# A change to a kernel

A Trainium2 kernel in raw Bass. Each change is traced through the code before it is run; then its result is given, and at the end why.

## The inputs

From the reference program:

~~~python
D_MODEL = 1024
BATCH = 1
SEQ = 256
DEPTH = 2
POOL_GROUPS = 4
POOL_GROUP_DIM = 128
POOL_WIDTH = POOL_GROUPS * POOL_GROUP_DIM
POOL_WINDOWS = (2, 4, 8, 16)
LRU_HEADS = 10
LRU_HEAD_DIM = 128
LRU_WIDTH = LRU_HEADS * LRU_HEAD_DIM
CONV_WIDTH = 4
LRU_C = 8.0
D_FF = 2816
EPS = 1e-6
IN_WIDTH = POOL_WIDTH + 2 * LRU_WIDTH + 2 * D_MODEL
GRID_W = 64
CTX_LEN = 256
N_MIXERS = 2
RMS_EPS = 1e-6
RW_HEAD = 64
RW_WIDTH = D_MODEL
RW_HEADS = RW_WIDTH // RW_HEAD
W_LORA = 64
A_LORA = 64
RW_IN_COLS = 4 * RW_WIDTH + 2 * (W_LORA + A_LORA)
RW_MIX_COLS = 3 * RW_WIDTH + 2 * (W_LORA + A_LORA)
GN_EPS = 64e-5
DA_HEADS = 8
DA_HEAD = 64
DA_VHEAD = 2 * DA_HEAD
DA_QW = DA_HEADS * 2 * DA_HEAD
DA_VW = DA_HEADS * DA_VHEAD
DA_GW = DA_VW
DA_IN_COLS = 2 * DA_QW + DA_VW + DA_GW
SUBLN_EPS = 1e-5
ROPE_THETA = 10000.0
ROPE_FREQS = DA_HEAD // 4
Q_BLOCK = 128
N_A = (DEPTH + 1) // 2
N_B = DEPTH // 2
_drawn_inputs = setup_inputs
def setup_inputs(seed=0):
    out = dict(first_inputs(seed))
    for name, value in second_inputs(seed + 1).items():
        if name != "x":
            out[name + "_2"] = value
    return out
def setup_inputs(seed=0):
    import zlib
    import numpy as np
    out = dict(_drawn_inputs(seed))
    spreads = {}
    factors = {'norm_ffn1': 4.375,
     'norm_mix': 3.768,
     'pool_b': 6.376,
     'conv_b': 3.109,
     'lru_b_a': 8.0,
     'lru_b_x': 8.0,
     'norm_ffn2': 5.512,
     'final_norm': 2.673,
     'norm_g_2': 6.323,
     'rw_w2_2': 64.0,
     'rw_a0_2': 6.805,
     'rw_a2_2': 7.511,
     'rw_ka_2': 2.861,
     'rw_gn_g_2': 64.0,
     'rw_gn_b_2': 64.0,
     'da_qn_2': 64.0,
     'da_kn_2': 64.0,
     'da_lam_2': 5.321,
     'da_subln_2': 64.0,
     'rw_kk_2': 8.0}
    for name, (base, spread) in spreads.items():
        noise = np.random.default_rng([zlib.crc32(name.encode()), seed]).standard_normal(out[name].shape)
        drawn = base * np.exp(spread * noise) if base else spread * noise
        out[name] = jnp.asarray(drawn.astype(out[name].dtype))
    for name, factor in factors.items():
        out[name] = (out[name] * factor).astype(out[name].dtype)
    return out
~~~

## The kernel

This version passes the check below. Parts that the changes do not touch are left out, as marked.

~~~python
import math
import numpy as np
import concourse.bass as bass
from concourse import mybir
F32 = mybir.dt.float32
ALU = mybir.AluOpType
ACT = mybir.ActivationFunctionType
AX_X = mybir.AxisListType.X
P = 128
D = 1024
DC = D // P
T = 256
# ... lines 13 to 18 left out
PAD = 16
LH = 10
CONV = 4
LRU_C = 8.0
SLOT_TILES = 16
RING = 5
BANKS = 8
def slots_of(tiles):
    return -(-tiles // (SLOT_TILES * RING)) * RING
FIRST_TILES = 2 * 3 * FC * DC + (PG + 2 * LH + 2 * DC) * DC + 2 * LH + PG + PG * DC + LH * DC + DC * DC
FIRST_SLOTS = slots_of(FIRST_TILES)
def columns(*sizes):
    at, n = {}, 0
    for name, size in sizes:
        at[name] = n
        n += size
    return at, n
P1, NP1 = columns(("norm_ffn1", DC), ("norm_mix", DC), ("norm_ffn2", DC), ("pool_b", PG), ("pool_scale", PG),
                  ("conv_w", CONV * LH), ("conv_b", LH), ("b_a", LH), ("b_x", LH))
HEAD = 64
PAIRS = D // (2 * HEAD)
LORA = 64
T2 = 2 * T
GN_EPS = 64e-5
DECAY = math.exp(-0.5)
CHUNK = 64
STEPS = T2 // CHUNK
LEVELS = 6
GROUPS = STEPS // 2
TURNS = PAIRS * GROUPS
U_BANKS = ((1, 256), (0, 256))
STACK_BANKS = (2, 5)
DA_HEADS = 8
GRID_W = 64
ROPE_FREQS = HEAD // 4
ROPE_THETA = 10000.0
SUBLN_EPS = 1e-5
LAM_INIT = 0.8 - 0.6 * math.exp(-0.3 * 1)
SCALE = HEAD ** -0.5
P2, NP2 = columns(("norm_g", 2 * DC), ("ada_b", 2 * 3 * DC), ("mu", 3 * DC + 2), ("w0", 2 * DC), ("a0", 2 * DC),
                  ("kk", DC), ("ka", DC), ("rk", DC), ("gn_g", DC), ("gn_b", DC), ("qn", 1), ("kn", 1), ("subln", 1))
MOD_CHUNKS = 4
MOD_TILES = 3 * DC // MOD_CHUNKS
SECOND_A_TILES = (4 * DC + 2) * DC
SECOND_B_TILES = DC * DC + 4 * DC * DC + DC * DC
SECOND_A_SLOTS, SECOND_B_SLOTS = slots_of(SECOND_A_TILES), slots_of(SECOND_B_TILES)
RING_AT_REST = RING + LAYERS * FIRST_SLOTS + SECOND_A_SLOTS
def constants():
    t = np.arange(T)
    inv = np.stack([1.0 / np.minimum(t + 1, w) for w in WINDOWS])
    i = np.arange(CHUNK)
    table = {
        "inv_count": np.broadcast_to(inv.reshape(1, -1), (P, PG * T)),
        "identity": np.eye(P),
        "same_head": np.kron(np.eye(2), np.ones((HEAD, HEAD))),
        "minus_earlier": np.tile(-1.0 * (i[:, None] < i[None, :]), (2, 1)),
        "one": np.tile(np.eye(CHUNK), (2, 1)),
        "writes_before": np.tile(np.concatenate([i[:, None] < i[None, :], i[:, None] <= i[None, :]], 1), (2, 1)),
    }
    for level in range(LEVELS):
        b = 1 << level
        below = (i[:, None] // (2 * b) == i[None, :] // (2 * b)) & (i[:, None] // b % 2 == 1) & (i[None, :] // b % 2 == 0)
        if level == 0:
            table["minus_below0"] = np.tile(-1.0 * below, (2, 1))
            table["minus_above0"] = np.tile(-1.0 * below.T, (2, 1))
        else:
            table[f"below{level}"] = np.tile(below | (i[:, None] == i[None, :]), (2, 1))
    f = np.arange(HEAD)
    freq = ROPE_THETA ** (-(f % ROPE_FREQS).astype(np.float32) / ROPE_FREQS)
    place = np.where((f // (2 * ROPE_FREQS) == 0)[:, None], (t // GRID_W)[None], (t % GRID_W)[None])
    angle = (place.astype(np.float32) * freq.astype(np.float32)[:, None]).astype(np.float32)
    turn = np.zeros((HEAD, HEAD))
    for m in range(HEAD):
        if f[m] // ROPE_FREQS % 2 == 0:
            turn[m + ROPE_FREQS, m] = -1.0
        else:
            turn[m - ROPE_FREQS, m] = 1.0
    table.update(rope_turn=np.kron(np.eye(2), turn), rope_cos=np.tile(np.cos(angle), (2, 1)),
                 rope_sin=np.tile(np.sin(angle), (2, 1)))
    return {k: np.asarray(v, np.float32) for k, v in table.items()}
# ... lines 99 to 113 stand in the diff
        self.names.append(name)
    def take_earlier(self, name, passed):
        by, n = self.taken_by[name]
        self.taken_by[name] = by, n - len(passed)
        for one in passed:
            by, n = self.taken_by[one]
            self.taken_by[one] = by, n + 1
    def close(self):
        if self.after is None:
# ... lines 123 to 143 stand in the diff
def first_order():
    o = Order(turns=LAYERS)
    def feed_forward(ffn):
        for j in range(FC):
            o.add((ffn, "a", j), "dve")
            if j == 0:
                o.add((ffn, "mean_square"), "act")
            o.add((ffn, "b", j), "dve")
            if j in MOD_AFTER:
                o.add(("mod", MOD_AFTER.index(j) + (0 if ffn == "ffn1" else 4)), "dve")
        for m in range(DC):
            o.add((ffn, "down", m), "dve")
    feed_forward("ffn1")
    for h in range(LH):
        o.add(("u_lru", h), "dve")
        if h == 0:
            o.add(("mix", "mean_square"), "act")
    for g in range(PG):
        o.add(("u_pool", g), "dve")
    for h in range(LH):
        o.add(("u_gelu", h), "dve")
    for h in range(LH):
        o.add(("gate_a", h), "act")
        o.add(("gate_x", h), "act")
    for m in range(2 * DC):
        o.add(("g_logit", m), "dve")
        if m < PG:
            o.add(("pool_mix", m), "dve")
    for name in ("pool_up", "lru_up", "w_out"):
        if name in MOD_BEFORE:
            o.add(("mod", 2 + MOD_BEFORE.index(name)), "dve")
        for m in range(DC):
            o.add((name, m), "dve")
    feed_forward("ffn2")
    return o.close()
FIRST = first_order()
FIRST_STEPS = 107
KK_AFTER = DC + 3
def second_a_order():
    o = Order(FIRST)
    o.add(("final", "mean_square"), "act")
    o.add(("rw", "mean_square"), "act")
    for m in (4 * DC, 4 * DC + 1, *range(4 * DC)):
        o.add(("rw_in", m), "act")
        if 0 <= m - KK_AFTER < PAIRS:
            o.add(("kk_sums", m - KK_AFTER), "act")
    return o.close()
SECOND_A = second_a_order()
PLACES = ("bk_turned", "middle", "v_turned", "kv", "end")
def scan_tiles(q, place):
    pair, g = divmod(q, GROUPS)
    inside, ahead, behind = 0 <= pair < PAIRS, pair + 1 < PAIRS, pair >= 1
    if place in ("bk_turned", "v_turned", "kv"):
        return [(place, q, "act")] if inside else []
    names = []
    if place == "middle":
        if q == 0:
            names += [("w", 1, 0, "act"), ("w", 1, 1, "act")]
        if g == 0 and pair >= -1 and ahead:
            names += [("kk_norm", pair + 1, "dve")]
        if g == 1 and inside:
            names += [("bonus", pair, "dve")]
        if g == 3 and behind:
            names += [("o_norm", pair - 1, "dve")]
    if place == "end":
        if g == 0 and pair >= -1 and ahead:
            names += [("a", pair + 1, 0, "act"), ("a", pair + 1, 1, "act")]
        if g == 1 and behind:
            names += [("o_mean", pair - 1, "dve")]
        if g == 2 and behind:
            names += [("o_var", pair - 1, "act")]
        if g == 3 and pair != -1 and pair + 2 < PAIRS:
            names += [("w", pair + 2, 0, "act"), ("w", pair + 2, 1, "act")]
# ... lines 217 to 236 stand in the diff
        o.add(item, "act")
        if i >= 1:
            o.add(("mean_square", i - 1), "act")
        if i >= 2:
            o.add(("turned", i - 2), "dve")
# ... lines 242 to 248 stand in the diff
    for i in range(HALVES):
        o.add(("scores", i, 0), "act")
        o.add(("scores", i, 1), "act")
        if i >= 1:
            o.add(("probs_turned", i - 1), "act")
        if i >= 2 and i % 2 == 0:
            o.add(("v_turned", i // 2), "act")
# ... lines 256 to 262 stand in the diff
            o.add(("o_sums", (i - 3) // 2), "act")
    for name in (("g", 2), ("probs_turned", HALVES - 1), ("g", 3), ("o", DA_HEADS - 1), ("g", 4), ("o_sums", DA_HEADS - 1),
                 ("g", 5), ("g", 6), ("o_scale", 0), ("o_scale", 1), ("g", 7), *(("o_scale", h) for h in range(2, DA_HEADS))):
        o.add(name, "dve" if name[0] in ("o", "o_scale") else "act")
    for m in range(DC):
        o.add(("da_out", m), "dve")
    for i in range(1, HALVES):
        behind = [("probs_turned", i - 1)] + ([("v_turned", i // 2)] if i % 2 == 0 else [])
        for name in behind:
            o.take_earlier(name, [("scores", i, 0), ("scores", i, 1)])
    return o.close()
SECOND_B = second_b_order()
class Semaphores:
    def __init__(self, nc):
        new = nc.alloc_semaphore
        self.slot_landed = [new(f"slot_landed_{r}") for r in range(RING)]
        self.bank_full = new("bank_full")
        self.slot_used = new("slot_used")
        self.loaded = new("loaded")
        self.stored = new("stored")
        self.tables_loaded = new("tables_loaded")
        self.tables_ready = new("tables_ready")
        self.dve_taken = new("dve_taken")
        self.act_taken = new("act_taken")
        self.dve_chain = new("dve_chain")
        self.x_scaled = new("x_scaled")
        self.x_squared = new("x_squared")
        self.gate_silu = new("gate_silu")
        self.hidden_written = new("hidden_written")
        self.conv_written = new("conv_written")
        self.gelu_done = new("gelu_done")
        self.lru_tanh_done = new("lru_tanh_done")
        self.lru_root_done = new("lru_root_done")
        self.lru_out_written = new("lru_out_written")
        self.g_done = new("g_done")
        self.pooled_written = new("pooled_written")
        self.y_written = new("y_written")
        self.log_done = new("log_done")
        self.c_silu = new("c_silu")
        self.mod_landed = [new(f"mod_landed_{b}") for b in range(2)]
        self.mod_product = new("mod_product")
        self.mod_summed = new("mod_summed")
        self.context_loaded = new("context_loaded")
        self.x_normed = new("x_normed")
        self.sq_ready = new("sq_ready")
        self.h_ready = new("h_ready")
        self.mixed = new("mixed")
        self.lora_in = new("lora_in")
        self.kk_squared = new("kk_squared")
        self.kk_rooted = new("kk_rooted")
        self.wa_ready = new("wa_ready")
        self.decays_summed = new("decays_summed")
        self.ends_taken = new("ends_taken")
        self.kk_inverse = new("kk_inverse")
        self.o_inverse = new("o_inverse")
        self.products_ready = new("products_ready")
        self.pool_chain = new("pool_chain")
        self.first_backward_ready = new("first_backward_ready")
        self.pair_ready = new("pair_ready")
        self.bonus_in = new("bonus_in")
        self.o_summed = new("o_summed")
        self.o_squared = new("o_squared")
        self.y_ready = new("y_ready")
        self.reversed_ready = new("reversed_ready")
        self.out_squared = new("out_squared")
        self.squared = new("squared")
        self.scaled = new("scaled")
        self.ctx_added = new("ctx_added")
        self.h_scaled = new("h_scaled")
        self.o_rooted = new("o_rooted")
        self.o_scales = new("o_scales")
        self.g_ready = new("g_ready")
        self.turned_in = new("turned_in")
        self.lam_in = new("lam_in")
        self.max_ready = new("max_ready")
        self.probs_ready = new("probs_ready")
        self.o_squared2 = new("o_squared2")
        self.attn_ready = new("attn_ready")
        self.first_gram_full = new("first_gram_full")
        self.stack_full = new("stack_full")
        self.gram_taken = new("gram_taken")
        self.inverse_begun = [new(f"inverse_begun_{b}") for b in range(2)]
        self.t_full = [new(f"t_full_{b}") for b in range(2)]
        self.t_masked = [new(f"t_masked_{b}") for b in range(2)]
        self.xy_full = [new(f"xy_full_{b}") for b in range(2)]
        self.xy_taken = [new(f"xy_taken_{b}") for b in range(2)]
        self.z_full = new("z_full")
        self.z_taken = new("z_taken")
        self.u_full = new("u_full")
# ... lines 352 to 355 left out
class Arena:
    def __init__(self, whole, at=0):
        self.whole, self.at = whole, at
        self.size = whole.shape[1]
# ... lines 360 to 371 left out
class Chain:
    def __init__(self, eng, sem):
        self.eng, self.sem, self.base, self.n = eng, sem, 0, 0
# ... lines 375 to 380 left out
class PeStream:
    def __init__(self, nc, pe, ring, psum, s):
        self.nc, self.pe, self.ring, self.psum, self.s = nc, pe, ring, psum, s
        self.to_release = 0
# ... lines 385 to 391 left out
    def bank(self, name, n=T):
        left = self.order.one_round_before(name, self.turn)
        if left is not None:
            self.pe.wait_ge(self.s.dve_taken if left[0] == "dve" else self.s.act_taken, left[1])
        return self.psum[:, self.order.bank(name), 0:n]
    def product(self, name, moving, n=T, ready=None, out=None, last=True):
        out = self.bank(name, n) if out is None else out
        for kc, rhs in enumerate(moving):
# ... lines 400 to 429 left out
def build(nc, weights, ada_in, x_in, p1_in, lam_in, const_in, ctx_in, p2_in, c_in, lora_in, lam_vec_in, out):
    s = Semaphores(nc)
    psum = nc.alloc_psum_tensor("psum", [P, BANKS, 512], F32)
    ring = nc.alloc_sbuf_tensor("ring", [P, RING, SLOT_TILES * P], F32)
# ... lines 434 to 576 left out
    with nc.Block() as block:
        @block.sync
        def _(sp):
# ... lines 580 to 595 left out
            for r in range(RING):
                if r == 0:
                    sp.wait_ge(s.act_taken, SCAN.taken(("bk_turned", TURNS - GROUPS - 1)))
                elif r == 1:
                    sp.wait_ge(s.act_taken, SCAN.taken(("bk_turned", TURNS - 1)))
                elif r == 2:
                    sp.wait_ge(s.act_taken, SCAN.taken(("v_turned", TURNS - 1)))
# ... lines 603 to 609 left out
            for m in range(DC):
                sp.wait_ge(s.dve_taken, SECOND_B.taken(("da_out", m)))
# ... lines 612 to 614 left out
        def _(pe):
# ... lines 616 to 682 left out
            st.start(SECOND_A)
            st.weights_from(LAYERS * FIRST_SLOTS // RING)
            st.all_banks_empty(SECOND_A)
# ... lines 686 to 697 left out
            for i, m in enumerate((4 * DC, 4 * DC + 1, *range(4 * DC))):
# ... lines 699 to 706 left out
            st.start(SCAN)
            st.all_banks_empty(SCAN)
# ... lines 709 to 789 left out
            def spread(out_, values):
                for c in range(4):
                    for h in range(2):
                        mm = mm_(out_[halves[h], c * P:(c + 1) * P], values[:, c, h:h + 1].to_broadcast([P, HEAD]), identity,
                                 start=True, stop=True)
                return mm
            def side(q, place):
                for name in scan_tiles(q, place):
# ... lines 798 to 800 left out
                    if kind == "kv":
                        pe.wait_ge(s.gram_taken, q + 1)
                        pe.wait_ge(s.act_taken, SCAN.taken(("v_turned", q)))
# ... lines 804 to 914 left out
            def rw_out(pieces):
                for kc, m in pieces:
                    pe.wait_ge(s.y_ready, kc + 1)
                    mm = sb.piece(psum[:, SECOND_B.bank(("rw_out", m)), :], gate[:, kc, :], kc == 0, False)
# ... lines 919 to 921 left out
            def some(n, pieces):
                part, pieces[:n] = pieces[:n], []
                rw_out(part)
# ... lines 925 to 943 left out
            pe.wait_ge(s.dve_taken, SCAN.taken(("o_norm", PAIRS - 1)))
            pe.wait_ge(s.act_taken, SCAN.taken(("o_var", PAIRS - 1)))
# ... lines 946 to 956 left out
            for m in range(DC):
                mm = sb.piece(psum[:, SECOND_B.bank(("rw_out", m)), :], gate[:, DC - 1, :], False, True)
# ... lines 959 to 992 left out
            for i, (kind, h) in enumerate(ITEMS):
# ... lines 994 to 1088 left out
            outs = [sb.bank(("da_out", m)) for m in range(4)]
# ... lines 1090 to 1097 left out
            for m in range(4, DC):
                sb.product(("da_out", m), [attn[:, h, :] for h in range(DA_HEADS)])
# ... lines 1100 to 1102 left out
        def _(act):
# ... lines 1104 to 1156 left out
            act.wait_ge(s.bank_full, SECOND_A.full(name))
            nc.scalar.activation(rms, psum[:, SECOND_A.bank(name), 0:T], ACT.Sqrt, bias=eps[:, 0:1]).then_inc(s.act_taken, 1)
# ... lines 1159 to 1163 left out
            act.wait_ge(s.bank_full, SECOND_A.full(name))
            nc.scalar.activation(norm_buf, psum[:, SECOND_A.bank(name), :], ACT.Sqrt, bias=eps[:, 0:1]).then_inc(s.act_taken, 1)
            for i, m in enumerate((4 * DC, 4 * DC + 1, *range(3 * DC))):
                act.wait_ge(s.bank_full, SECOND_A.full(("rw_in", m)))
                if i >= 2:
                    act.wait_ge(s.mixed, i - 1)
                nc.scalar.activation(shift_pad[:, i % 2, :, 1:T + 1],
                                     psum[:, SECOND_A.bank(("rw_in", m)), :].rearrange("p (s t) -> p s t", s=2),
                                     ACT.Copy).then_inc(s.act_taken, 1)
                n = m - KK_AFTER
                if 0 <= n < PAIRS:
                    name = ("kk_sums", n)
                    act.wait_ge(s.bank_full, SECOND_A.full(name))
                    nc.scalar.activation(kk_root[:, n, :, :],
                                         psum[:, SECOND_A.bank(name), 0:8].rearrange("p (c h) -> p c h", h=2),
# ... lines 1179 to 1184 left out
            act.wait_ge(s.act_taken, SECOND_A.taken(("kk_sums", PAIRS - 1)))
            nc.scalar.activation(kk_root, kk_root, ACT.Sqrt, bias=eps[:, 1:2]).then_inc(s.kk_rooted, 1)
            for i in range(2):
                act.wait_ge(s.mixed, i + 1)
                for d, rows in enumerate((slice(0, HEAD), slice(HEAD, P))):
                    nc.scalar.activation(lora_of[rows, i, d, :], lora_lo[rows, i, :],
                                         ACT.Copy if i else ACT.Tanh).then_inc(s.lora_in, 1)
            for m in range(3 * DC, 4 * DC):
                act.wait_ge(s.bank_full, SECOND_A.full(("rw_in", m)))
                nc.scalar.activation(gate[:, m - 3 * DC, :], psum[:, SECOND_A.bank(("rw_in", m)), :],
                                     ACT.Silu).then_inc(s.act_taken, 1)
            def scan_tile(*name):
                act.wait_ge(s.bank_full, SCAN.full(name))
                return psum[:, SCAN.bank(name), :]
# ... lines 1199 to 1206 left out
            def take_gates(kind, n):
# ... lines 1208 to 1217 left out
                act.wait_ge(s.act_taken, SCAN.taken((kind, n, 1)))
                nc.scalar.activation(dst, dst, ACT.Identity, scale=scale, bias=bias).then_inc(s.wa_ready, 1)
            def side_head(q):
# ... lines 1221 to 1230 left out
                if g == 2 and pair >= 1:
                    act.wait_ge(s.dve_taken, SCAN.taken(("o_mean", pair - 1)))
                    nc.scalar.activation(kk_sq, rkv[:, DC + pair - 1, :], ACT.Square).then_inc(s.o_squared, 1)
                if g == 3 and pair >= 1:
                    src = scan_tile("o_var", pair - 1)[:, 0:8].rearrange("p (c h) -> p c h", h=2)
                    if pair >= 2:
                        act.wait_ge(s.dve_taken, SCAN.taken(("o_norm", pair - 2)))
# ... lines 1238 to 1274 left out
            def take_u(k):
                q, jj = divmod(k, 2)
                act.wait_ge(s.u_full, k + 1)
                for h, (bank, at) in enumerate(U_BANKS):
# ... lines 1279 to 1326 left out
            for m in range(DC):
                act.wait_ge(s.ctx_added, m + 1)
                nc.scalar.activation(sq2[:, m, 0:T], xx[:, m, 0:T], ACT.Square).then_inc(s.out_squared, 1)
                act.wait_ge(s.dve_taken, SECOND_B.taken(("rw_out", m)))
# ... lines 1331 to 1347 left out
            for i, (kind, h) in enumerate(ITEMS):
# ... lines 1349 to 1409 left out
        def _(pool):
# ... lines 1411 to 1418 left out
            with pool.Fori(0, LAYERS) as lay:
                for m in range(3 * DC):
# ... lines 1421 to 1428 left out
                    for c in range(2):
                        step = ((lay * 3 * DC + m) * 2 + c) * 3
                        for n, (dst, a_, b_) in enumerate((
# ... lines 1432 to 1441 left out
            for q in range(-GROUPS, (PAIRS + 1) * GROUPS):
# ... lines 1443 to 1445 left out
                if g == 1:
# ... lines 1447 to 1450 left out
                    if ahead:
                        pool.wait_ge(s.dve_taken, SCAN.taken(("kk_norm", n)))
# ... lines 1453 to 1455 left out
                if g == 2 and ahead:
# ... lines 1457 to 1461 left out
                    if n >= 1:
                        pool.wait_ge(s.dve_taken, SCAN.taken(("bonus", n - 1)))
                    tt(tmp2, tmp, rkv[:, DC + n, :], ALU.mult).then_inc(s.bonus_in, 1)
                if g == 3 and behind:
                    o_ = rkv[:, DC + was, :]
                    pool.wait_ge(s.dve_taken, SCAN.taken(("o_norm", was)))
# ... lines 1468 to 1471 left out
        def _(dve):
# ... lines 1473 to 1615 left out
            dve.wait_ge(s.act_taken, SECOND_A.taken(("final", "mean_square")))
# ... lines 1617 to 1635 left out
            modulated_norm(0, SECOND_A, ("rw", "mean_square"))
            for i, m in enumerate((4 * DC, 4 * DC + 1, *range(3 * DC))):
                dve.wait_ge(s.act_taken, SECOND_A.taken(("rw_in", m)))
# ... lines 1639 to 1660 left out
            def side_head(q):
                pair, g = divmod(q, GROUPS)
                if g == 2 and pair >= 1:
                    name = ("o_mean", pair - 1)
                    o_ = rkv[:, DC + pair - 1, :]
                    take2(SCAN, tt(o_, o_, full2(SCAN, name), ALU.subtract), name)
            def side_middle(q):
                pair, g = divmod(q, GROUPS)
                if g == 0 and -1 <= pair < PAIRS - 1:
# ... lines 1670 to 1673 left out
                    ins = stt(kk_buf, rkv[:, DC + n, :], p2_col("kk", n), full2(SCAN, name), ALU.mult, ALU.mult)
                    take2(SCAN, ins, name)
                if g == 1 and 0 <= pair < PAIRS:
                    name = ("bonus", pair)
                    take2(SCAN, tt(rkv[:, pair, :], full2(SCAN, name), rkv[:, 2 * DC + pair, :], ALU.mult), name)
                if g == 3 and pair >= 1:
                    name = ("o_norm", pair - 1)
                    o_ = rkv[:, DC + pair - 1, :]
                    ins = stt(o_, o_, p2_col("gn_g", pair - 1), full2(SCAN, name), ALU.mult, ALU.mult)
                    take2(SCAN, ins, name)
            def invert_deviation(q):
                pair, g = divmod(q, GROUPS)
                if g == 3 and pair >= 1:
                    dve.wait_ge(s.act_taken, SCAN.taken(("o_var", pair - 1)))
# ... lines 1688 to 1718 left out
            def take_z(k):
                dve.wait_ge(s.z_full, k + 1)
                q, jj = divmod(k, 2)
                if jj == 0:
                    dve.wait_ge(s.act_taken, SCAN.taken(("kv", q)))
# ... lines 1724 to 1777 left out
            def add_gated(m, c):
                part = slice(c * T, (c + 1) * T)
                return stt(xx[:, m, part], psum[:, SECOND_B.bank(("rw_out", m)), part], mod[:, 0, 2 * DC + m, c:c + 1],
                           xx[:, m, part], ALU.mult, ALU.add)
            for m in range(DC):
                dve.wait_ge(s.bank_full, SECOND_B.full(("rw_out", m)))
                add_gated(m, 0).then_inc(s.ctx_added, 1)
                take_b(add_gated(m, 1), "rw_out", m, wait=False)
            dve.wait_ge(s.dve_taken, SECOND_B.taken(("rw_out", DC - 1)))
# ... lines 1787 to 1836 left out
            for m in range(DC):
                src = tile_b("da_out", m, n=T)
                take_b(stt(xx[:, m, T:], src, mod[:, 1, 2 * DC + m, 1:2], xx[:, m, T:], ALU.mult, ALU.add),
                       "da_out", m, wait=False)
# ... lines 1841 to 1845 left out
def kernel(**inputs):
    import concourse.bacc as bacc
    from concourse.bass_utils import run_bass_kernel_spmd
    a = {k: np.asarray(v_) for k, v_ in inputs.items()}
    parts = []
    for l in range(LAYERS):
        part = []
        def feed_forward(ffn):
            up = tiles(a[ffn + "_w_up"][l])
            for j in range(FC):
                part.append(up[j])
                part.append(up[FC + j])
# ... lines 1858 to 1864 left out
        for h in range(LH):
            part.append(a["lru_w_a"][l, h][None])
            part.append(a["lru_w_x"][l, h][None])
        for m in range(2 * DC):
            part.append(w_in[g0 + m])
            if m < PG:
                part.append(a["pool_w"][l, m][None])
# ... lines 1872 to 1885 left out
    rw_out, da_out = tiles(a["rw_out_2"][0]), tiles(a["da_out_2"][0])
    third = np.concatenate([t_.reshape(-1, P, P) for t_ in (
        *(rw_out[m0:m1, :DC - 1].transpose(1, 0, 2, 3) for m0, m1 in ((0, 4), (4, 6), (6, 8))), rw_out[:, DC - 1],
        da_in[DC:2 * DC], da_in[:DC], da_in[2 * DC:], da_out[:4].transpose(1, 0, 2, 3), da_out[4:])])
# ... lines 1890 to 1907 left out
    arrays = {
        "weights": stream, "ada": ada, "x": feature_major(a["x"]), "p1": np.ascontiguousarray(p1),
        "lam": np.ascontiguousarray(lam), "const": np.ascontiguousarray(np.concatenate(list(CONST.values()), 1)),
# ... lines 1911 to 1914 left out
    args = [nc.dram_tensor("in_" + n, v_.shape, F32, kind="ExternalInput").ap() for n, v_ in arrays.items()]
    out = nc.dram_tensor("out", (P, DC, T), F32, kind="ExternalOutput").ap()
    build(nc, *args, out)
    r = run_bass_kernel_spmd(nc, [{"in_" + n: v_ for n, v_ in arrays.items()}], core_ids=[0])
    got = r.results[0]["out"]
    return got.transpose(2, 1, 0).reshape(1, T, D)
~~~

## The check

Each version is built for the chip and then run in the instruction-level simulator with its race detector on. The run must end, and the outputs must be finite and agree with the reference within bounds. A version can fail by a data race, a semaphore race, a deadlock, NaN or inf, wrong values, a read of memory that it has not written, or a refusal by the build. The simulator fills memory that was never written with NaN and refuses most reads of bytes that still belong to an earlier tile.

## Change 1, to the kernel above

~~~diff
--- before.py
+++ after.py
@@ -99,15 +99,20 @@
 CONST = constants()
 C_AT, C_COLS = columns(*((k, v.shape[1]) for k, v in CONST.items()))
 class Order:
-    def __init__(self, after=None, turns=1, banks=range(BANKS)):
-        self.after, self.turns, self.banks = after, turns, list(banks)
+    def __init__(self, after=None, turns=1, **lanes):
+        self.after, self.turns = after, turns
+        self.banks = {lane: list(banks) for lane, banks in lanes.items()} or {"main": list(range(BANKS))}
+        self.in_lane = {lane: [] for lane in self.banks}
+        self.lane_place = {}
         self.place, self.taken_by = {}, {}
         self.names = []
         self.count = {"dve": 0, "act": 0}
         self.full0 = 0 if after is None else after.full0 + after.turns * len(after.names)
         self.taken0 = None if after is None else {
             e: after.taken0[e] + after.turns * after.count[e] for e in ("dve", "act")}
-    def add(self, name, by):
+    def add(self, name, by, lane="main"):
+        self.lane_place[name] = lane, len(self.in_lane[lane])
+        self.in_lane[lane].append(name)
         self.count[by] += 1
         self.taken_by[name] = by, self.count[by]
         self.place[name] = len(self.names)
@@ -123,21 +128,22 @@
             self.taken0 = dict(self.count)
         return self
     def bank(self, name):
-        return self.banks[self.place[name] % len(self.banks)]
+        lane, place = self.lane_place[name]
+        return self.banks[lane][place % len(self.banks[lane])]
     def full(self, name, turn=0):
         return self.full0 + turn * len(self.names) + self.place[name] + 1
     def taken(self, name, turn=0):
         by, n = self.taken_by[name]
         return self.taken0[by] + turn * self.count[by] + n
     def one_round_before(self, name, turn=0):
-        place = self.place[name] - len(self.banks)
-        if place >= 0:
-            name = self.names[place]
+        lane, place = self.lane_place[name]
+        names, banks = self.in_lane[lane], len(self.banks[lane])
+        if place >= banks:
+            name = names[place - banks]
             return self.taken_by[name][0], self.taken(name, turn)
         if self.after is not None:
             return None
-        bank = self.bank(name)
-        name = [n for i, n in enumerate(self.names) if i % len(self.banks) == bank][-1]
+        name = [n for i, n in enumerate(names) if i % banks == place][-1]
         return self.taken_by[name][0], self.taken(name, turn - 1)
 MOD_AFTER = (FC // 2, FC - 1)
 MOD_BEFORE = ("pool_up", "w_out")
@@ -217,20 +223,19 @@
     return names
 FIRST_Q = -GROUPS - 1
 def scan_order():
-    o = Order(SECOND_A, banks=(6, 7))
+    o = Order(SECOND_A, main=(6, 7))
     for q in range(FIRST_Q, (PAIRS + 1) * GROUPS):
         for place in PLACES:
             for *name, by in scan_tiles(q, place):
                 o.add(tuple(name), by)
     return o.close()
 SCAN = scan_order()
-RW_OUT_BANKS = (2, 3, 4, 5, 0, 1, 6, 7)
 ITEMS = tuple(("k", h) for h in range(DA_HEADS)) + tuple(("q", h) for h in range(DA_HEADS))
 HALVES = 2 * DA_HEADS
 def second_b_order():
-    o = Order(SCAN, banks=RW_OUT_BANKS)
+    o = Order(SCAN, main=(2, 3, 4, 5, 0, 1, 6), values=(7,))
     for m in range(DC):
-        o.add(("rw_out", m), "dve")
+        o.add(("rw_out", m), "dve", "values" if m == DC - 1 else "main")
     o.add(("da_mean_square", 0), "act")
     o.add(("da_mean_square", 1), "act")
     for i, item in enumerate(ITEMS):
@@ -242,7 +247,7 @@
     last = len(ITEMS) - 1
     o.add(("mean_square", last), "act")
     o.add(("turned", last - 1), "dve")
-    o.add(("v", 0), "act")
+    o.add(("v", 0), "act", "values")
     o.add(("turned", last), "dve")
     o.add(("lam",), "act")
     o.add(("v_turned", 0), "act")
@@ -256,7 +261,7 @@
         if i >= HALVES - 2:
             o.add(("g", i - HALVES + 2), "act")
         elif i % 2 == 1:
-            o.add(("v", i // 2 + 1), "act")
+            o.add(("v", i // 2 + 1), "act", "values")
         if i >= 2 and i % 2 == 0:
             o.add(("o", i // 2 - 1), "dve")
         if i >= 3 and i % 2 == 1:
~~~

### Trace

1. The diff, hunk by hunk.
 - `Order.__init__`/`add`: banks become a dict of lanes. `add` takes `lane="main"` and records `lane_place` and `in_lane`. The counts behind `bank_full`, `dve_taken` and `act_taken` are still made over all names.
 - `bank`/`one_round_before`: both now work inside the lane.
 - `scan_order`: `banks=(6, 7)` becomes `main=(6, 7)`.
 - `RW_OUT_BANKS` is removed. SECOND_B gets main (2,3,4,5,0,1,6) and values (7,), with `rw_out` 7 in values.
 - `("v", 0)` and `("v", i // 2 + 1)` move to values. The other SECOND_B tiles share seven banks.

2. Constructor calls. `Order(turns=LAYERS)` and `Order(FIRST)` leave `lanes` empty, so `{} or {"main": [0..7]}` applies. SCAN gives {"main": [6,7]}. The positional `"values" if ... else "main"` fits `add(name, by, lane)`. `take_earlier` only touches `taken_by`, so it is unaffected. Whether an omitted line reads `order.banks` or `RW_OUT_BANKS` cannot be seen; the printed users call `bank`, `full` and `taken`.

3. FIRST. Place 8 gives names[0], as before. Place 3 on a later turn: the old filter was `i % 8 == bank` with bank 3, the new one is `i % 8 == 3`. These agree, because banks 0..7 are the identity. SECOND_A and SCAN have `after` set, so the first round returns None, as before. SCAN has one lane, so it has the same banks and waits. These three orders are unchanged.

4. Hand-over from SCAN to SECOND_B. `rw_out` 0..6 get 2,3,4,5,0,1,6 and `rw_out` 7 gets values place 0, bank 7. This is the old list exactly, so the manual waits before those pieces (`o_norm`, `o_var`, others not shown) still guard the same banks. `full` keeps global places, so the PE issue order and the `bank_full` numbers do not move.

5. Values lane. v(0) has place 1, and 1 >= 1 gives names[0] = `rw_out` 7 with "dve". DVE reads bank 7 twice, and `take_b(add_gated(m, 1), ...)` is attached to the second read. v(1), added at i=1, waits for v(0) by "act"; v(7), at i=13, waits for v(6). Can a wait on v(j) stall forever? v(j) is added at i=2j-1 and `v_turned` j at i=2j, before v(j+1) at i=2j+1. ACT takes v(j) before `v_turned` j in its count, so v(j) needs nothing from v(j+1). No cycle. There are eight v tiles, and no other tile uses bank 7 after `rw_out` 7.

6. Main lane, start. `da_mean_square` 0 has main place 7: bank 2, waits `rw_out` 0. Item 0 has place 9: bank 4, waits `rw_out` 2. `mean_square` 1 has place 13: bank 6, waits `rw_out` 6. `turned` 0 has place 14: bank 2, waits `da_mean_square` 0. Each name is the previous holder of its bank.

7. Middle of the items loop, with three main tiles per i. Seven back from item i is `turned` i-5 (dve), where the old order had `mean_square` i-4. `mean_square` i-1 waits item i-2; `turned` i-2 waits `mean_square` i-3. Can `turned` i-5 be stuck behind work PE has not issued? In the old order `mean_square` i-1 itself waited for `turned` i-5, so DVE needs nothing from `mean_square` i-1 onward to take it. Only item i lies between, and a head five later is no input of that rotation by the printed order. The DVE body is left out, so this part rests on the order alone.

8. Tail of that phase. After item 15: `mean_square` 14, `turned` 13, `mean_square` 15, `turned` 14, `turned` 15, lam, `v_turned` 0 in main. lam waits `turned` 12, `v_turned` 0 waits item 15, scores (0,0) waits `mean_square` 14, scores (0,1) waits `turned` 13, scores (1,0) waits `mean_square` 15, scores (1,1) waits `turned` 14, `probs_turned` 0 waits `turned` 15. All are tiles of a finished phase.

9. Attention, middle. Even i has five main tiles: two scores, `probs_turned` i-1, `v_turned`, o. Odd i has four plus v. Where the old eight-tile window held one v, the new predecessor is identical: scores (i,0) for even i waits `probs_turned` i-3, `probs_turned` i-1 waits o(i/2-2), `v_turned` waits scores (i-1,0), and o waits scores (i-1,1).
 New ones at odd i: scores (i,1) waits `o_sums` of trip i-2, and `probs_turned` i-1 waits scores (i-1,0), formerly an `o_sums`.

10. Is the second a cycle, given `take_earlier`? For even trip i-1 the adds are scores, scores, `probs_turned` i-2, `v_turned`, with act counts 1,2,3,4. First call: `probs_turned` becomes 1, scores 2,3. Second call: `v_turned` becomes 2, scores 3,4. ACT thus takes scores (i-1,0) after `probs_turned` i-2 and `v_turned`, both issued by PE in trip i-1, and before `probs_turned` i-1. The count waited for is reachable before PE issues `probs_turned` i-1, which has to turn those probabilities anyway. No loop.

11. Last trips, where g replaces v and, from scores (15,0) on, no seven-tile window holds a v. scores (15,0) waits `o_sums` 5; scores (15,1) waits scores (14,0), taken after `probs_turned` 13 and `v_turned` 7, both issued. `probs_turned` 14 waits scores (14,1). g(1) waits `probs_turned` 13, `o_sums` 6 waits `v_turned` 7, g(2) waits g(0), `probs_turned` 15 waits o(6), g(3) waits scores (15,0), o(7) waits scores (15,1). In ACT's count scores 15 follow `probs_turned` 14 and precede g(1). `o_scale` 0 waits `probs_turned` 15, g(7) waits o(7), `o_scale` 7 waits `o_scale` 1. None points forward.

12. `outs = [sb.bank(("da_out", m)) for m in range(4)]` holds four banks open at once. They are four consecutive main places, hence four different banks, with predecessors g(7), `o_scale` 2, 3, 4. `da_out` 4 waits `o_scale` 5, 5 waits `o_scale` 6, 6 waits `o_scale` 7, and 7 waits `da_out` 0. `outs` stands after the loops that fill the earlier tiles, so these predecessors appear to be issued; those loops are not printed.

13. Does some code rely on neighbouring banks for a scores pair? Formerly scores (0,0) had place 61, cycle index 5, bank 1, and scores (0,1) had bank 6. They were not adjacent, so a two-bank access pattern was not in use for that pair.

14. PSUM safety. The Trainium skill's page on PSUM says accesses by two engines must be kept apart by bank × quadrant and that `first_mm` clears the bank's bits. One live tile per bank, each released by the taking instruction's own increment, satisfies both. No operand, shape or engine is new.

15. Lost waits. Some waits changed engine (`probs_turned` 0: v(0) on act became `turned` 15 on dve). An SBUF read that relied on the old bank wait would be exposed. For v(0), `v_turned` 0 reads its copy before `probs_turned` 0 was ever issued, so that wait was not its guard. No printed line leans on such a wait.

16. Weighing. The riskiest new access is PE writing v(j+1) into bank 7 right after v(j). It is closed by `name = names[place - banks]`, which yields v(j) and its act count. The remaining risk is in the undisplayed PE and DVE loops, whose order against the seven-bank window could close a cycle; every traced predecessor lies behind its successor. The forecast is a pass.

Verdict before the run: it passes the check (chance of passing: 84 in 100).

### Result

The version deadlocked.

~~~text
DeadlockException: Deadlock detected!
simulate(): machine quiescent with 6 timeline(s) still parked — deadlock:
  Core 0: PE waits for DVE, DVE waits for PE.
  The program has branches, so an instruction said to be still to come may never run.
  Core 0: PE is stuck at I-11687 (EventSemaphore, just before kernel.py:423): dve_taken (Sem111) is 602 and must be >= 603. DVE I-20056 (TensorScalarPtr, kernel.py:1839) would add 1, but DVE is stuck at it; 11 more instructions would add to it.
  Core 0: DVE is stuck at I-20056 (TensorScalarPtr, kernel.py:1839): bank_full (Sem105) is 765 and must be >= 766. PE I-11695 (Matmult, kernel.py:1050) would add 1, but comes 7 instructions after I-11687, where PE is stuck; 11 more instructions would add to it.
  Core 0: PL is stuck at I-20105 (EventSemaphore, just after kernel.py:1475): barrier_Pool_Activation_PE_DVE_SP_gather (Sem96) is 1 and must be >= 4. SP I-20102 (Drain, just after kernel.py:617) would add 1, but comes 13 instructions after I-20124, where SP is stuck; 2 more instructions would add to it.
  Core 0: SP is stuck at I-20124 (FusedRegOps, just before kernel.py:614): slot_used (Sem106) is 244 and must be >= 245. PE I-11746 (Matmult, kernel.py:410) would add 3, but comes 47 instructions after I-11687, where PE is stuck; 2 more instructions would add to it.
  Core 0: ACT is stuck at I-20097 (EventSemaphore, just after kernel.py:1413): barrier_Pool_Activation_PE_DVE_SP_release (Sem97) is 0 and must be >= 1. PL I-20106 (EventSemaphore) would add 4, but comes 1 instruction after I-20105, where PL is stuck.
~~~

## Trying a fix

PE needs `dve_taken` 603 and has 602; DVE, whose instruction would supply 603, needs `bank_full` 766. Twelve `dve_taken` increments remain: eight `da_out` and `o_scale` 4 to 7. So 603 and 766 both belong to `o_scale` 4, whose matmul comes seven instructions after PE's stop. Step 12 named that predecessor of `da_out` 3 but took it as issued; likely `outs` reserves four banks before the remaining `o_scale` tiles. In `main=(2, 3, 4, 5, 0, 1, 6)` seven back is `o_scale` 4; with eight banks it was `o_scale` 3. Four open outputs plus four scales need eight banks. Bank 7 is idle after v(7), so `da_out` 3 can take it. Adding it to `values` leaves the v tiles alone and needs no reordering of PE.

~~~diff
--- before.py
+++ after.py
@@ -271,5 +271,5 @@
         o.add(name, "dve" if name[0] in ("o", "o_scale") else "act")
     for m in range(DC):
-        o.add(("da_out", m), "dve")
+        o.add(("da_out", m), "dve", "values" if m == 3 else "main")
     for i in range(1, HALVES):
         behind = [("probs_turned", i - 1)] + ([("v_turned", i // 2)] if i % 2 == 0 else [])
~~~

`da_out` 0 to 3 now wait for g(7), `o_scale` 2, `o_scale` 3 and v(7), all ahead of the stop. `da_out` 4 to 7 wait for `o_scale` 4 to 7, exactly as with eight banks. Global counts stay unchanged. A left-out line that assumes particular `da_out` banks, or a race hidden earlier by the deadlock, could still fail the run, but the restored predecessors make a pass likely. Chance of passing: 92 in 100.

The patched version passed the check.

The run confirms that moving `da_out` 3 removes the deadlock; the patched version was not run on a chip. It cures the fault without added order, and gives up only bank 7 being free after v(7). "Four open outputs plus four scales need eight banks" is too strong: scales may share banks, and the fixed rotation asked for more. That `outs` claims early rests partly on left-out lines. By the printed rotation, moving `o_scale` 4 to `values` should serve too; that was not run.

## Why change 1 failed

PE cannot pass a wait whose increment depends on its own later instruction; the rule comes from the message and the code. Before the change, the eight-bank rotation protected `outs`, because it reached back far enough to name only tiles that PE had already filled: `o_scale` 3, not `o_scale` 4, for `da_out` 3. A chip would hang too (not run); the Trainium skill's page on debugging hangs lists unsatisfiable semaphore waits as a cause.

The trace in hindsight. Step 12 went wrong. It said the predecessors "appear to be issued" because `outs` "stands after the loops that fill the earlier tiles". That was assumed; the tiles' place in `Order` was taken for PE's issue order at this spot.

Printed code pointed the other way. The stream holds `da_out[:4].transpose(1, 0, 2, 3)` but plain `da_out[4:]`, so the first four outputs accumulate head by head in four open banks, a layout that suits work started before every head is scaled. The predecessors were never compared with those of the old order here, although steps 7 and 9 made that comparison elsewhere.

Step 16 repeats the error with "every traced predecessor lies behind its successor": true of the list, not of waits taken ahead of their place. Step 9's general formulas also fail at the edge trips: `v_turned` 1 waits scores (0,1), o(0) waits scores (1,0), scores (3,1) waits `probs_turned` 0, and o(6) waits `probs_turned` 12. None of these is part of the deadlock, and the patched version passed with them unchanged.

To carry over. When a bank rotation changes, recompute the predecessor of every tile, first of those whose bank is claimed early or in a batch, and compare it with the old predecessor. Require that PE has issued that predecessor, and whatever else its release needs from PE, before the claim, not merely that it comes earlier in the order list.
